# A change to a kernel

A Trainium2 kernel in raw Bass. Each change is traced through the code before it is run; then its result is given, and at the end why.

## The inputs

From the reference program:

~~~python
D_MODEL = 1024
BATCH = 1
SEQ = 256
DEPTH = 2
GRID_W = 64
CTX_LEN = 256
HEAD_DIM = 64
N_HEADS_A = 8
N_KV_A = 2
N_HEADS_B = 8
N_KV_B = 2
N_HEADS_N = 8
BRANCH_WIDTH = 8 * HEAD_DIM
N_BRANCHES = 3
Q_BLOCK = 128
WINDOW = 128
NA_ROWS = 8
NA_COLS = 16
ROPE_THETA = 10000.0
N_EXPERTS = 16
N_GROUPS = 4
EXPERTS_PER_GROUP = N_EXPERTS // N_GROUPS
TOP_K = 2
D_FF_EXPERT = 512
EPS = 1e-6
NEG_INF = -1e30
ATTN_SCALE = HEAD_DIM ** -0.5
IN_SPLITS = (N_HEADS_A * HEAD_DIM, N_KV_A * HEAD_DIM, N_KV_A * HEAD_DIM,
             N_HEADS_B * HEAD_DIM, N_KV_B * HEAD_DIM, N_KV_B * HEAD_DIM,
             N_HEADS_N * HEAD_DIM, N_HEADS_N * HEAD_DIM, N_HEADS_N * HEAD_DIM,
             N_BRANCHES * D_MODEL)
IN_COLS = sum(IN_SPLITS)
IN_OFFSETS = tuple(int(o) for o in np.cumsum(IN_SPLITS)[:-1])
kernel_name = 'hybrid_dit_parallel_attn_moe'
_drawn_inputs = setup_inputs
def setup_inputs(seed: int = 0) -> dict:
    key = jax.random.key(seed)
    ks = jax.random.split(key, 24)
    def nrm(k, shape, s):
        return jax.random.normal(k, shape, jnp.float32) * s
    return {
        'x': nrm(ks[0], (BATCH, SEQ, D_MODEL), 1.0),
        'c': nrm(ks[1], (BATCH, D_MODEL), 1.0),
        'ctx': nrm(ks[2], (BATCH, CTX_LEN, D_MODEL), 1.0),
        'c_ctx': nrm(ks[3], (D_MODEL,), 1.0),
        'w_mod': nrm(ks[4], (DEPTH, D_MODEL, 6 * D_MODEL), 0.5 * D_MODEL ** -0.5),
        'b_mod': nrm(ks[5], (DEPTH, 6 * D_MODEL), 0.02),
        'norm1': 1.0 + nrm(ks[6], (DEPTH, D_MODEL), 0.1),
        'norm2': 1.0 + nrm(ks[7], (DEPTH, D_MODEL), 0.1),
        'w_in': nrm(ks[8], (DEPTH, D_MODEL, IN_COLS), D_MODEL ** -0.5),
        'q_norm_a': 1.0 + nrm(ks[9], (DEPTH, HEAD_DIM), 0.1),
        'k_norm_a': 1.0 + nrm(ks[10], (DEPTH, HEAD_DIM), 0.1),
        'sink_b': nrm(ks[11], (DEPTH, N_HEADS_B), 1.0),
        'rpb_n': nrm(ks[12], (DEPTH, N_HEADS_N, 2 * NA_ROWS - 1, 2 * NA_COLS - 1), 0.5),
        'w_branch': nrm(ks[13], (DEPTH, N_BRANCHES, BRANCH_WIDTH, D_MODEL), BRANCH_WIDTH ** -0.5),
        'w_out': nrm(ks[14], (DEPTH, D_MODEL, D_MODEL), D_MODEL ** -0.5),
        'w_router': nrm(ks[15], (D_MODEL, N_EXPERTS), D_MODEL ** -0.5),
        'router_bias': nrm(ks[16], (N_EXPERTS,), 0.01),
        'w_e_gate': nrm(ks[17], (DEPTH, N_EXPERTS, D_MODEL, D_FF_EXPERT), D_MODEL ** -0.5),
        'w_e_up': nrm(ks[18], (DEPTH, N_EXPERTS, D_MODEL, D_FF_EXPERT), D_MODEL ** -0.5),
        'w_e_down': nrm(ks[19], (DEPTH, N_EXPERTS, D_FF_EXPERT, D_MODEL), D_FF_EXPERT ** -0.5),
        'final_norm': 1.0 + nrm(ks[20], (D_MODEL,), 0.1),
    }
def setup_inputs(seed=0):
    import zlib
    import numpy as np
    out = dict(_drawn_inputs(seed))
    spreads = {}
    factors = {'q_norm_a': 5.666, 'k_norm_a': 3.109, 'sink_b': 8.0}
    for name, (base, spread) in spreads.items():
        noise = np.random.default_rng([zlib.crc32(name.encode()), seed]).standard_normal(out[name].shape)
        drawn = base * np.exp(spread * noise) if base else spread * noise
        out[name] = jnp.asarray(drawn.astype(out[name].dtype))
    for name, factor in factors.items():
        out[name] = (out[name] * factor).astype(out[name].dtype)
    return out
~~~

## The kernel

This version passes the check below. Parts that the changes do not touch are left out, as marked.

~~~python
from contextlib import ExitStack
import concourse.bass as bass
from concourse import mybir
F32 = mybir.dt.float32
F16 = mybir.dt.float16
BF16 = mybir.dt.bfloat16
I32 = mybir.dt.int32
ALU = mybir.AluOpType
ACT = mybir.ActivationFunctionType
AX = mybir.AxisListType.X
P = 128
D = 1024
KD = D // P
L = 2
SEQ, CTX = 256, 256
NT = (SEQ + CTX) // P
NLAT = SEQ // P
DH = 64
H = 8
NB = 3
BW = H * DH
GRID_W = 64
CW = 512
NE = 16
NBIAS = 4
NPROB = 6
HALF = P // 2
HEAVY = (7, 2)
NG = 4
DFF = 512
CAP = P
PASS = NE * CAP
NMOD = 6 * D // CW
RING = (0, 1, 3, 4, 2, 5)
AHEAD = 3
H1_ROWS = (6, 7, 8, 9)
MOD_GAP = 8
MOD_BANK = (0, 1, 2, 3, 0, 1, 2, 3, 0, 1, 2, 3, 0, 4, 5, 0, 4, 5, 3, 4, 0, 1, 2, 3)
SLOTS = 6
UNIT = KD * CW
EPS = 1e-6
NEG = -1e30
A, B, N = range(NB)
Q_COL = (0, 768, 1536)
KV_COL = (512, 1280)
KN_COL, VN_COL, GATE_COL = 2048, 2560, 3072
T_IDENT = 0
T_ROPEC = T_IDENT + P
T_ROPES = T_ROPEC + NLAT * DH
T_IOTA = T_ROPES + NLAT * DH
T_RANK = T_IOTA + P
T_EBASE = T_RANK + NE
T_EPS = T_EBASE + NE
T_COLS = T_EPS + 1
M_BAND = 0
M_COLWIN = M_BAND + NLAT * CW
M_COLS = M_COLWIN + SEQ
H_PRE = 0
H_ONE = H_PRE + P
H_TOK = H_ONE + P
H_COLS = H_TOK + NT
def queries(l):
    return range(NT if l == 0 else NLAT)
def proj_units(l):
    nq = len(queries(l))
    return [("kvab", NT), ("qa", nq), ("qb", nq), ("kn", NT), ("vn", NT), ("qn", nq)]
def proj_jobs(l):
    return [(u, t) for u, n in proj_units(l) for t in range(n)]
def att_pairs(l):
    return [(b, t, j) for b in range(NB) for t in queries(l) for j in range(H // 2)]
def head(b, j, side):
    return 2 * j + side if b == N else 4 * side + j
NAT = [sum(sum(u != "vn" for u, _ in proj_jobs(x)) for x in range(l + 1)) for l in range(L)]
def biased(b, t):
    return b == B or (b == N and t < NLAT)
def merge_jobs(l):
    return [(n, half, t) for n in range(NB) for half in range(2) for t in queries(l)]
def before(jobs, l):
    return sum(len(jobs(x)) for x in range(l))
def full_rows(l, q):
    if q < 2:
        return True
    return q % 2 == 0 if l == 0 else q < 2 + HEAVY[l]
def first_row(l, q):
    return sum(CAP if full_rows(l, i) else HALF for i in range(q))
def fulls(n):
    return sum(full_rows(*divmod(i, NE)) for i in range(n))
def y_stores(l, q):
    return sum(1 if full_rows(*divmod(i, NE)) else 2 for i in range(NE * l + q + 1) if i % 2 == q % 2)
def stored_before(l, q):
    return y_stores(l, q) - (1 if full_rows(l, q) else 2)
def out_jobs(l):
    return [(t, half) for t in queries(l) for half in range(2)]
# ... lines 94 to 97 left out
    def put(key, slot, dmas):
        order.append((key, slot, last[slot]))
        total[slot] += 16 * dmas
        landed[key] = (slot, total[slot])
        last[slot] = key
# ... lines 103 to 109 left out
        first = SLOTS - len(names) % SLOTS if l == 0 else 0
# ... lines 111 to 118 left out
def build(nc, t_in, out):
    x, c, ctx_in, c_ctx = t_in["x"], t_in["c"], t_in["ctx"], t_in["c_ctx"]
    sections, landed, held = plan_units()
    mod_d = nc.dram_tensor("mod_d", [L, 2, 6 * D], F32, kind="Internal").ap()
    hs_d = [nc.dram_tensor(f"hs_d{l}", [first_row(l, NE) + (NT - 1) * PASS, D], F32, kind="Internal").ap() for l in range(L)]
    h2_d = [nc.dram_tensor(f"h2_d{l}", [len(queries(l)) * P, D], F32, kind="Internal").ap() for l in range(L)]
    y_d = [nc.dram_tensor(f"y_d{l}", [first_row(l, NE) + (NT - 1) * PASS, D], F32, kind="Internal").ap() for l in range(L)]
    with ExitStack() as es:
        def sb(name, shape, dt=F32):
            return es.enter_context(nc.sbuf_tensor(name + "_sb", shape, dt))
        def sem(name):
            return es.enter_context(nc.semaphore(name))
        ring = sb("ring", [P, SLOTS, KD, CW])
        X = sb("X", [P, NT, D])
        HT = sb("HT", [P, KD, NT * P])
        QR = sb("QR", [P, NB * 4 * NT * P])
        KR = sb("KR", [P, 6 * D])
        MB = sb("MB", [P, 4 * D])
        WK = sb("WK", [P, 2 * D])
        tab = sb("tab", [P, T_COLS])
# ... lines 139 to 149 left out
        hrs = sb("hrs", [P, H])
        cT = sb("cT", [P, KD, 2])
        mx = sb("mx", [P, NPROB])
        mx2 = sb("mx2", [P, NPROB])
# ... lines 154 to 166 left out
        flag = sb("flag", [P, 1], I32)
        bank = [es.enter_context(nc.psum_tensor(f"bank{i}", [P, CW], F32)) for i in range(8)]
        ident = tab[:, T_IDENT:T_IDENT + P]
        WR = [ring[:, s] for s in range(SLOTS)]
        wdown = [ring[:, s].rearrange("p a b -> p (a b)").rearrange("p (k n) -> p k n", k=4) for s in range(SLOTS)]
        qT = [QR[:, b * 4 * NT * P:(b + 1) * 4 * NT * P].rearrange("p (j n) -> p j n", j=4) for b in range(NB)]
        kT = [KR[:, 0:512].rearrange("p (j n) -> p j n", j=1), KR[:, 512:1024].rearrange("p (j n) -> p j n", j=1),
              KR[:, 1024:3072].rearrange("p (j n) -> p j n", j=4)]
        vAB = KR[:, 3072:4096].rearrange("p (t b n) -> p t b n", t=NT, b=2)
        vN = KR[:, 4096:6144].rearrange("p (t n) -> p t n", t=NT)
        Y = KR[:, 0:4096].rearrange("p (t n) -> p t n", t=NT)
        gout = KR[:, 4096:6144].rearrange("p (s n) -> p s n", s=2)
        modb = MB[:, :].rearrange("p (s a n) -> p s a n", s=2, a=2)
        r_sc, r_sel, r_key, r_o1, r_o2, r_pos = (
            MB[:, NT * NE * i:NT * NE * (i + 1)].rearrange("p (t e) -> p t e", t=NT) for i in range(6))
        r_o12 = MB[:, NT * NE * 3:NT * NE * 5].rearrange("p (k t e) -> p k t e", k=2, t=NT)
        r_pair = MB[:, 512:512 + NT * NG * 6].rearrange("p (g k) -> p g k", k=6)
        r_g, r_gk = (MB[:, 640 + NT * NG * i:640 + NT * NG * (i + 1)].rearrange("p (t g) -> p t g", t=NT)
                     for i in range(2))
        r_num, r_base, r_light, r_move, r_row, r_rank = (MB[:, 1024 + NE * i:1040 + NE * i] for i in range(6))
        r_more = MB[:, 1280:1280 + NE * NE].rearrange("p (a b) -> p a b", a=NE)
        r_two = MB[:, 1536:1536 + 2 * NT * NE].rearrange("p (k t e) -> p k t e", k=2, t=NT)
        slotf = MB[:, 704:704 + 2 * NT].rearrange("p (k t) -> p k t", k=2)
        nat = [MB[:, 512 * i:512 * i + 512] for i in range(2)]
        hn_a, rope1, rope2, hsq = (MB[:, 512 * i:512 * i + 512] for i in range(2, 6))
        sbank = [bank[0], bank[1], bank[2], bank[7]]
        bias = [WK[:, SEQ * i:SEQ * i + SEQ] for i in range(NBIAS)]
        probs = [MB[:, 520 * i:520 * i + CW + 1] for i in range(NPROB)]
        hn = [WK[:, D * i:D * i + D] for i in range(2)]
        PT = [WK[:, 1024 + 512 * i:1536 + 512 * i].rearrange("p (k q) -> p k q", k=4) for i in range(2)]
        sg = [WK[:, 512 * i:512 * i + 512] for i in range(2)]
        wtmp = [WK[:, 1024 + 512 * i:1536 + 512 * i] for i in range(2)]
        junk = [[MB[:, D * t:D * t + D] for t in range(NT)],
                [WK[:, D * (t % 2):D * (t % 2) + D] for t in range(NT)],
                [QR[:, 4 * D:5 * D], QR[:, 5 * D:6 * D], KR[:, 0:D], KR[:, D:2 * D]]]
        bmod = [QR[0:2, CW * j:CW * j + CW] for j in range(NMOD)] +\
               [QR[0:2, 4 * D + CW * j:4 * D + CW * j + CW] for j in range(4)] +\
               [KR[0:2, CW * j:CW * j + CW] for j in range(4)] + [WK[0:2, CW * j:CW * j + CW] for j in range(4)]
        nrow = [[KR[0:2, 2 * D:3 * D], KR[0:2, 0:D]], [KR[0:2, 2 * D:3 * D]] * 2]
        mrow = [KR[0:2, c0:c0 + CW] for c0 in (3 * D, 3 * D + CW, D, D + CW)]
        crow = X[0:2, 3, :]
        h2n = [QR[:, D * t:D * t + D] for t in range(NT)]
        hg = [QR[:, D * i:D * i + D] for i in range(2)]
        hgT = [QR[:, 2 * D + D * i:3 * D + D * i].rearrange("p (k n) -> p k n", k=KD) for i in range(2)]
        esg = QR[:, 4096:4608]
        ea = QR[:, 4608:5120]
# ... lines 213 to 250 left out
        exp_done = sem("exp_done")
        p_norm = sem("p_norm")
        pt_tr = sem("pt_tr")
        pt_copied = sem("pt_copied")
        pv_mm = sem("pv_mm")
        o_copied = sem("o_copied")
        gate_mm = sem("gate_mm")
        branch_mm = sem("branch_mm")
        sig_ready = sem("sig_ready")
        merged = sem("merged")
        y_tr = sem("y_tr")
        y_copied = sem("y_copied")
        out_mm = sem("out_mm")
        x_att = sem("x_att")
        router_mm = sem("router_mm")
        score_ready = sem("score_ready")
        sel_ready = sem("sel_ready")
        pos_mm = sem("pos_mm")
        slot_ready = sem("slot_ready")
        order_ready = sem("order_ready")
        rows_put = sem("rows_put")
        rows_set = sem("rows_set")
        flag_ready = sem("flag_ready")
        hg_in = [sem(f"hg_in{i}") for i in range(2)]
        hg_tr = sem("hg_tr")
        hgT_copied = sem("hgT_copied")
        eg_mm = sem("eg_mm")
        eu_mm = sem("eu_mm")
        silu_done = sem("silu_done")
        ea_ready = sem("ea_ready")
        ea_tr = sem("ea_tr")
        eaT_copied = sem("eaT_copied")
        ed_mm = sem("ed_mm")
        yd_lo = sem("yd_lo")
        yd_hi = sem("yd_hi")
        y_out = [sem(f"y_out{i}") for i in range(2)]
        ygat_in = [sem(f"ygat_in{t}") for t in range(NT)]
        x_moe = sem("x_moe")
        out_store = sem("out_store")
        sp = [{n: sem(f"sp{l}_{n}") for n in (
            "onehot", "idx_mm", "idx", "pad", "rows_in", "w_in", "hg_tr", "hgT", "up_mm", "silu", "a", "a_tr", "aT",
            "down_mm", "y", "stored", "step")} for l in range(L)]
        def releases(key):
# ... lines 294 to 315 left out
        def _(eng):
# ... lines 317 to 344 left out
            def expert_source(l, e, j):
                w = t_in[("w_e_gate", "w_e_up", "w_e_down")[j]]
                w = w[l, e] if isinstance(e, int) else w[l, bass.ds(e, 1)].rearrange("o k n -> (o k) n")
                return w.rearrange("(k p) n -> p k n", p=P)
            def load_expert(l, q, e, j):
                slot = 3 * (q % 2) + j
                if q < 2:
                    eng.wait_ge(*releases(held[l, slot][0]))
                else:
                    n = NE * l + q - 1
                    eng.wait_ge((eg_mm, eu_mm, ed_mm)[j], n * (2 if j == 2 else 1))
                dst = wdown[slot] if j == 2 else WR[slot]
                eng.dma_start(dst, expert_source(l, e, j)).then_inc(w_in_slot[slot], 16)
            def load_bias(l, n):
                t, h = divmod(n, H)
                for half in range(2):
                    r = 2 * t + half
                    dst = bias[n % NBIAS][GRID_W * half:GRID_W * half + GRID_W].rearrange("c (i k) -> c i k", i=4)
                    eng.dma_start(dst, t_in["rpb"][l, h, 7 - r:11 - r].rearrange("i c k -> c i k"))\
                        .then_inc(bias_in[n % NBIAS], 16)
            def load_biases(l):
                pairs = att_pairs(l)
                first = before(att_pairs, l) + pairs.index((N, 0, 0))
                eng.wait_ge(nat_copied, NAT[l])
                for n in range(NLAT * H):
                    if n >= NBIAS:
                        eng.wait_ge(nm_ready, 2 * first + n - NBIAS + 1)
                    load_bias(l, n)
            for l in range(L):
# ... lines 374 to 412 left out
        def _(eng):
            dma = eng.dma_start
            def load_bmod(l, dst, first):
                n = dst.shape[-1]
                dma(dst, t_in["b_mod"][l, CW * first:CW * first + n].unsqueeze(0).broadcast_to([2, n]))\
                    .then_inc(bmod_in[l], 16)
            def load_norm(l, i):
                dma(nrow[l][i], t_in[("norm1", "norm2")[i]][l].unsqueeze(0).broadcast_to([2, D]))\
                    .then_inc(bmod_in[l], 16)
            def store_mod(l, j):
                i = NMOD * l + j
                eng.wait_ge(mod_row, i + 1)
                dma(mod_d[l, :, CW * j:CW * j + CW], mrow[i % (2 if l else 4)]).then_inc(mod_store[i % 4], 16)
            def mod_stored(count):
                for i in range(4):
                    eng.wait_ge(mod_store[i], 4 * count)
            def load_modb(l, first):
                for s in range(2):
                    for a, part in ((0, first + 1), (1, first)):
                        dma(modb[:, s, a], mod_d[l, s, part * D:(part + 1) * D].unsqueeze(0).broadcast_to([P, D]))\
                            .then_inc(modb_in, 16)
# ... lines 434 to 443 left out
            dma(tabh[:, :], t_in["tabh"]).then_inc(const_in, 16)
            dma(sink[:, :, :], t_in["sink_b"].unsqueeze(0).broadcast_to([P, L, H])).then_inc(const_in, 16)
            dma(rbias[:, :], t_in["router_bias"].unsqueeze(0).broadcast_to([P, NE])).then_inc(const_in, 16)
            dma(wr[:, :, :], t_in["w_router"].rearrange("(k p) e -> p k e", p=P)).then_inc(const_in, 16)
            def load_gout(l, part):
                for s in range(2):
                    dma(gout[:, s], mod_d[l, s, part * D:(part + 1) * D].unsqueeze(0).broadcast_to([P, D]))\
                        .then_inc(gout_in, 16)
            for l in range(L):
                nq = len(queries(l))
                M0, M = before(att_pairs, l), len(att_pairs(l))
                for i, name in enumerate(("q_norm_a", "k_norm_a")):
                    dma(gq[:, i], t_in[name][l].unsqueeze(0).broadcast_to([P, DH])).then_inc(gq_in, 16)
                if l == 0:
                    eng.wait_ge(const_in, 80)
                eng.wait_ge(nat_copied, NAT[l])
                some = t_in["x"][:, 0:HALF].broadcast_to([first_row(l, NE) // HALF, HALF, D])
                dma(hs_d[l][0:first_row(l, NE)].rearrange("(c p) d -> c p d", p=HALF), some).then_inc(rows_set, 16)
                for n in range(NLAT * H):
# ... lines 463 to 474 left out
                    load_norm(1, 0)
                for t in range(nq):
                    eng.wait_ge(hn_ready, NT * (2 * l + 1) + t + 1)
                    dma(h2_d[l][P * t:P * t + P], h2n[t]).then_inc(h2_store[t % 2], 16)
                eng.wait_ge(x_att, before(out_jobs, l) + 2 * nq)
                load_gout(l, 5)
                if l == 0:
                    store_mod(1, 0)
                for i in range(2):
                    eng.wait_ge(h2_store[i], 8 * (NT * l + nq))
                eng.wait_ge(rows_set, 16 * (l + 1))
                eng.wait_ge(slot_ready, l + 1)
                for t in range(nq):
                    for k in range(2):
                        eng.indirect_dma_start(hs_d[l], bass.IndirectOffsetOnAxis(ap=slot_i[:, k, t:t + 1], axis=0),
                                               h2n[t], None).then_inc(rows_put, 16)
                eng.wait_ge(rows_put, 32 * (NT * l + nq))
                def load_rows(q):
                    n = NE * l + q
                    rows = CAP if full_rows(l, q) else HALF
                    if n >= 2:
                        eng.wait_ge(hg_tr, n - 1)
                    dma(hg[q % 2][0:rows], hs_d[l][first_row(l, q):first_row(l, q) + rows]).then_inc(hg_in[q % 2], 16)
                load_rows(0)
                load_rows(1)
                if l == 0:
                    for j in range(1, 5):
                        store_mod(1, j)
                    load_norm(1, 1)
                    for j in range(5, MOD_GAP):
                        store_mod(1, j)
                    eng.wait_ge(flag_ready, 1)
                    load_bmod(1, WK[0:2, 0:2 * D], MOD_GAP)
                    load_modb(1, 0)
                load_rows(2)
                for q in range(NE):
                    if q + 3 < NE:
                        load_rows(q + 3)
                    n = NE * l + q
                    eng.wait_ge(yd_lo, n + 1)
                    eng.wait_ge(yd_hi, fulls(n + 1))
                    if full_rows(l, q):
                        dma(y_d[l][first_row(l, q):first_row(l, q) + CAP], yd[q % 2]).then_inc(y_out[q % 2], 16)
                    else:
                        for half in range(2):
                            rows = slice(first_row(l, q), first_row(l, q) + HALF)
                            dma(y_d[l][rows, CW * half:CW * half + CW],
                                yd[q % 2][HALF * half:HALF * half + HALF, 0:CW]).then_inc(y_out[q % 2], 16)
                for i in range(2):
                    eng.wait_ge(y_out[i], 16 * y_stores(l, NE - 2 + i))
                def gather_outputs(table):
                    for t in range(nq):
                        for k in range(2):
                            eng.indirect_dma_start(ygat[t][k], None, table,
                                                   bass.IndirectOffsetOnAxis(ap=slot_i[:, k, t:t + 1], axis=0))\
                                .then_inc(ygat_in[t], 16)
# ... lines 531 to 550 left out
                if l == 0:
                    for j in range(MOD_GAP, NMOD):
                        store_mod(1, j)
            dma(modb[:, 0, 0], t_in["final_norm"].unsqueeze(0).broadcast_to([P, D])).then_inc(const_in, 16)
            for t in range(NLAT):
                eng.wait_ge(hn_ready, NT * 3 + NLAT + t + 1)
# ... lines 557 to 559 left out
        def _(eng):
            act = eng.activation
            eng.dma_start(crow[0:1], c).then_inc(c_in, 16)
            eng.dma_start(crow[1:2], c_ctx.unsqueeze(0)).then_inc(c_in, 16)
            eng.dma_start(tab[:, :], t_in["tab"]).then_inc(tab_in, 16)
            eng.wait_ge(cT_mm, 1)
            act(cT[:, :, :].rearrange("p k s -> p (k s)"), bank[7][:, 0:2 * KD], ACT.Silu).then_inc(cT_ready, 1)
            for t in range(NLAT):
                eng.dma_start(X[:, t], x[0, P * t:P * t + P]).then_inc(x_in, 16)
# ... lines 569 to 571 left out
            def norm_root(t, squares):
                nonlocal n_norm
                act(squares[t], X[:, t], ACT.Square, accum_out=ssq[:, t:t + 1]).then_inc(sq_done, 1)
                n_norm += 1
                eng.wait_ge(sq_done, n_norm)
                act(rms[:, t:t + 1], ssq[:, t:t + 1], ACT.Sqrt, bias=tab[:, T_EPS:T_EPS + 1], scale=1.0 / D)\
                    .then_inc(rms_done, 1)
            def copy_h(n, t):
                eng.wait_ge(h_tr, n + 1)
                for g in range(2):
                    src = bank[4 + 2 * (t % 2) + g][:, :].rearrange("p (k q) -> p k q", k=4)
                    act(HT[:, 4 * g:4 * g + 4, P * t:P * t + P], src, ACT.Copy).then_inc(h_copied, 1)
# ... lines 584 to 586 left out
            for l in range(L):
# ... lines 588 to 603 left out
                def copy_nat(u, t):
                    nonlocal n_nat
                    eng.wait_ge(nat_tr, n_nat + 1)
                    src = bank[4 + n_nat % 2][:, :].rearrange("p (j q) -> p j q", j=4)
                    cols = slice(P * t, P * t + P)
                    if u == "kvab":
                        dst = KR[:, 0:1024].rearrange("p (j n) -> p j n", j=2)[:, :, cols]
                        act(dst, src[:, 0:2], ACT.Copy).then_inc(nat_copied, 1)
                    else:
                        dst = kT[N] if u == "kn" else qT["abn".index(u[1])]
                        act(dst[:, :, cols], src, ACT.Copy).then_inc(nat_copied, 1)
                    n_nat += 1
# ... lines 616 to 698 left out
                def copy_hgT(q):
                    n = NE * l + q
                    eng.wait_ge(hg_tr, n + 1)
                    if n >= 2:
                        eng.wait_ge(eu_mm, n - 1)
                    if full_rows(l, q):
                        for g in range(2):
                            src = bank[6 + g][:, :].rearrange("p (k q) -> p k q", k=4)
                            act(hgT[q % 2][:, 4 * g:4 * g + 4], src, ACT.Copy).then_inc(hgT_copied, 1)
                    else:
                        src = bank[6][:, :].rearrange("p (k q) -> p k q", k=KD)
                        act(hgT[q % 2][:, :, 0:HALF], src, ACT.Copy).then_inc(hgT_copied, 1)
                def silu(q):
                    n = NE * l + q
                    eng.wait_ge(eg_mm, n + 1)
                    if n:
                        eng.wait_ge(ea_ready, n)
                    if full_rows(l, q):
                        act(esg, bank[0][:, :], ACT.Silu).then_inc(silu_done, 1)
                    else:
                        act(esg[0:HALF], bank[0][HALF:P, :], ACT.Silu).then_inc(silu_done, 1)
                def store_hi(q):
                    n = NE * l + q
                    if full_rows(l, q):
                        eng.wait_ge(ed_mm, 2 * n + 2)
                        if n >= 2:
                            eng.wait_ge(y_out[q % 2], 16 * stored_before(l, q))
                        act(yd[q % 2][:, CW:D], bank[5][:, :], ACT.Copy).then_inc(yd_hi, 1)
# ... lines 727 to 737 left out
                with eng.If(most > CAP):
# ... lines 739 to 741 left out
                    with eng.Fori(0, (NT - 1) * NE) as n:
                        eng.wait_ge(q["hg_tr"], n + 1)
                        for g in range(2):
                            src = bank[6 + g][:, :].rearrange("p (k q) -> p k q", k=4)
# ... lines 746 to 752 left out
        def _(eng):
            tt, ts, stt = eng.tensor_tensor, eng.tensor_scalar, eng.scalar_tensor_tensor
            steps = [0]
            def link(ins):
                ins.then_inc(dve_step, 1)
                steps[0] += 1
                eng.wait_ge(dve_step, steps[0])
# ... lines 760 to 779 left out
            def inverse_root(t):
                nonlocal n_norm
                n_norm += 1
                eng.wait_ge(rms_done, n_norm)
                link(eng.reciprocal(rstd[:, t:t + 1], rms[:, t:t + 1]))
            def modulated(t, dst):
                nonlocal n_hn
                s = 0 if t < NLAT else 1
                inverse_root(t)
                if n_hn >= 2:
                    eng.wait_ge(h_tr, n_hn - 1)
                link(stt(dst, X[:, t], rstd[:, t:t + 1], modb[:, s, 0], ALU.mult, ALU.mult))
                tt(dst, dst, modb[:, s, 1], ALU.add).then_inc(hn_ready, 1)
                n_hn += 1
# ... lines 794 to 802 left out
            for l in range(L):
                nq = len(queries(l))
                eng.wait_ge(gq_in, 32 * (l + 1))
                def heads(v, k):
                    return v.rearrange("p (h d) -> p h d", h=k)
# ... lines 808 to 834 left out
                def pair_view(v, source):
                    if source:
                        return v.rearrange("p (g j d) -> p g j d", g=2, j=4)
                    return v.rearrange("p (j g d) -> p g j d", g=2, j=4)
                def same_view(v, source):
                    return v
# ... lines 841 to 885 left out
                for s in range(M + 1):
                    if s < M:
# ... lines 888 to 892 left out
                        for side in range(2):
# ... lines 894 to 897 left out
                            if not biased(b, t):
                                eng.tensor_reduce(nm, bk[:, first:CW], AX, ALU.max, negate=True).then_inc(nm_ready, 1)
                                continue
                            dst, m1, m2 = probs[i], mx[:, i:i + 1], mx2[:, i:i + 1]
# ... lines 902 to 952 left out
                def bc(v, k):
                    return v.unsqueeze(2).broadcast_to([P, nq, k])
                R = [P, nq, NE]
                sc, sel, key, o1, o2, pos = (v[:, 0:nq] for v in (r_sc, r_sel, r_key, r_o1, r_o2, r_pos))
                rank = tab[:, T_RANK:T_RANK + NE].unsqueeze(1).broadcast_to(R)
                rank4 = tab[:, T_RANK:T_RANK + NG].unsqueeze(1).broadcast_to([P, nq, NG])
                eng.wait_ge(score_ready, l + 1)
                link(tt(sel, sc, rbias[:, :].unsqueeze(1).broadcast_to(R), ALU.add))
                g4 = sel.rearrange("p t (g e) -> p (t g) e", g=NG)
                pr = r_pair[:, 0:nq * NG]
# ... lines 963 to 967 left out
                link(eng.tensor_reduce(m, gs, AX, ALU.max))
                link(tt(gs, gs, bc(m, NG), ALU.is_equal))
                link(tt(gk, gs, rank4, ALU.mult))
                link(eng.tensor_reduce(m, gk, AX, ALU.max))
                link(tt(gs, gk, bc(m, NG), ALU.is_equal))
                link(ts(gk, gs, -1.0, -NEG, ALU.add, ALU.mult))
                def per_group(v):
                    return v.rearrange("p t g -> p (t g)").unsqueeze(2).broadcast_to([P, nq * NG, NG])
                link(tt(g4, g4, per_group(gs), ALU.mult))
                link(tt(g4, g4, per_group(gk), ALU.add))
                for k, o in enumerate((o1, o2)):
                    link(eng.tensor_reduce(m, sel, AX, ALU.max))
                    link(tt(o, sel, bc(m, NE), ALU.is_equal))
                    link(tt(key, o, rank, ALU.mult))
                    link(eng.tensor_reduce(m, key, AX, ALU.max))
                    link(tt(o, key, bc(m, NE), ALU.is_equal))
                    if k == 0:
                        link(stt(sel, o, 2 * NEG, sel, ALU.mult, ALU.add))
                link(tt(key, o1, o2, ALU.add))
                eng.tensor_copy(selh[:, 0:nq], key).then_inc(sel_ready, 1)
                if l == 0:
                    mod_rows(NMOD)
                def per_expert(v):
                    return v.unsqueeze(1).broadcast_to(R)
                ebase = tab[:, T_EBASE:T_EBASE + NE]
                first = bank[1][:, 0:nq * NE].rearrange("p (t e) -> p t e", t=nq)
                held_by = bank[1][:, nq * NE:nq * NE + NE]
                free = NE - 2
                more, rank_of = r_more[:, 0:free, 0:free], r_rank[:, 2:NE]
                square = [P, free, free]
                eng.tensor_copy(r_base[:, 0:2], ebase[:, 0:2])
                ts(r_light[:, 0:2], ebase[:, 0:2], 0.0, None, ALU.mult)
                eng.wait_ge(pos_mm, l + 1)
                link(stt(r_num, held_by, float(NE), tab[:, T_RANK:T_RANK + NE], ALU.mult, ALU.add))
                link(tt(more, r_num[:, 2:NE].unsqueeze(1).broadcast_to(square),
                        r_num[:, 2:NE].unsqueeze(2).broadcast_to(square), ALU.is_gt))
                link(eng.tensor_reduce(rank_of, more, AX, ALU.add))
                ts(r_light[:, 2:NE], rank_of, float(HEAVY[l]), None, ALU.is_ge)
                if l == 0:
                    pair = CAP + HALF
                    link(ts(r_base[:, 2:NE], rank_of, float(pair), 2.0 * CAP, ALU.mult, ALU.add))
                    link(stt(r_base[:, 2:NE], r_light[:, 2:NE], float(CAP - HEAVY[l] * pair), r_base[:, 2:NE],
                             ALU.mult, ALU.add))
                else:
                    ts(r_base[:, 2:NE], rank_of, float(CAP), 2.0 * CAP, ALU.mult, ALU.add)
                    link(ts(r_row[:, 2:NE], rank_of, float(HALF), 2.0 * CAP + HALF * HEAVY[l], ALU.mult, ALU.add))
                    link(tt(r_base[:, 2:NE], r_base[:, 2:NE], r_row[:, 2:NE], ALU.min))
                link(stt(pos, first, float(HALF), per_expert(r_light), ALU.is_ge, ALU.mult))
                link(stt(posm[:, 0:nq], pos, float(CAP - HALF), first, ALU.mult, ALU.add))
                if l == 0:
                    link(ts(r_row[:, 2:NE], rank_of, 2.0 * CAP, 2.0 * CAP, ALU.mult, ALU.add))
                    stt(r_row[:, 2:NE], r_light[:, 2:NE], -float((2 * HEAVY[l] - 1) * CAP), r_row[:, 2:NE],
                        ALU.mult, ALU.add)
                else:
                    ts(r_row[:, 2:NE], rank_of, float(CAP), 2.0 * CAP, ALU.mult, ALU.add)
                stt(r_move, ebase, float(first_row(l, NE) - PASS), r_base, ALU.add, ALU.subtract)
                link(ts(pos, posm[:, 0:nq], float(CAP), None, ALU.is_ge))
                for r in range(2, NT):
                    link(stt(pos, posm[:, 0:nq], float(CAP * r), pos, ALU.is_ge, ALU.add))
                v = r_key[:, 0:nq]
                link(stt(v, pos, float(PASS - CAP), posm[:, 0:nq], ALU.mult, ALU.add))
                link(stt(pos, pos, 0.5, per_expert(r_move), ALU.is_ge, ALU.mult))
                link(tt(v, v, pos, ALU.add))
                link(tt(v, v, per_expert(r_base), ALU.add))
                pick = [P, 2, nq, NE]
                link(tt(r_two[:, :, 0:nq], v.unsqueeze(1).broadcast_to(pick), r_o12[:, :, 0:nq], ALU.mult))
                link(eng.tensor_reduce(slotf[:, :, 0:nq], r_two[:, :, 0:nq], AX, ALU.add))
                eng.tensor_copy(slot_i[:, :, 0:nq], slotf[:, :, 0:nq]).then_inc(slot_ready, 1)
                link(tt(more, r_row[:, 2:NE].unsqueeze(1).broadcast_to(square),
                        ebase[:, 2:NE].unsqueeze(2).broadcast_to(square), ALU.is_equal))
                link(tt(more, more, ebase[:, 2:NE].unsqueeze(1).broadcast_to(square), ALU.mult))
                link(eng.tensor_reduce(r_num[:, 2:NE], more, AX, ALU.add))
                ts(order[:, 2:NE], r_num[:, 2:NE], 1.0 / CAP, None, ALU.mult).then_inc(order_ready, 1)
                link(stt(r_light, r_light, float(CAP - HALF), held_by, ALU.mult, ALU.add))
                link(eng.tensor_reduce(cnt[:, :], r_light, AX, ALU.max))
                link(tt(pos, o1, o2, ALU.add))
                link(stt(posm[:, 0:nq], posm[:, 0:nq], 1.0, pos, ALU.add, ALU.mult))
                link(ts(posm[:, 0:nq], posm[:, 0:nq], -1.0, None, ALU.add))
                link(tt(r_two[:, :, 0:nq], sc.unsqueeze(1).broadcast_to(pick), r_o12[:, :, 0:nq], ALU.mult))
                link(eng.tensor_reduce(r_w[:, 0:nq, :].rearrange("p t k -> p k t"), r_two[:, :, 0:nq], AX, ALU.add))
                link(tt(m, r_w[:, 0:nq, 0], r_w[:, 0:nq, 1], ALU.add))
# ... lines 1049 to 1055 left out
                def gated(q):
                    n = NE * l + q
                    eng.wait_ge(silu_done, n + 1)
                    eng.wait_ge(eu_mm, n + 1)
                    if n:
                        eng.wait_ge(ea_tr, n)
                    if full_rows(l, q):
                        tt(ea, esg, bank[1][:, :], ALU.mult).then_inc(ea_ready, 1)
                    else:
                        tt(ea[0:HALF], esg[0:HALF], bank[0][0:HALF, :], ALU.mult).then_inc(ea_ready, 1)
                def store_lo(q):
                    n = NE * l + q
                    eng.wait_ge(ed_mm, 2 * n + (1 if full_rows(l, q) else 2))
                    if n >= 2:
                        eng.wait_ge(y_out[q % 2], 16 * stored_before(l, q))
                    eng.tensor_copy(yd[q % 2][:, 0:CW], bank[4][:, :]).then_inc(yd_lo, 1)
                def copy_eaT(q):
                    n = NE * l + q
                    rows = P if full_rows(l, q) else HALF
                    eng.wait_ge(ea_tr, n + 1)
                    eng.tensor_copy(eaT[:, :, 0:rows], bank[2][:, 0:4 * rows].rearrange("p (k q) -> p k q", k=4))\
                        .then_inc(eaT_copied, 1)
# ... lines 1078 to 1110 left out
                def add_experts(t):
                    eng.wait_ge(ygat_in[t], 32 * (l + 1))
                    y0, y1 = ygat[t]
                    link(ts(y0, y0, r_w[:, t, 0:1], None, ALU.mult))
                    link(stt(y0, y1, r_w[:, t, 1:2], y0, ALU.mult, ALU.add))
                    link(tt(y0, y0, gout[:, 0 if t < NLAT else 1], ALU.mult))
                    tt(X[:, t], X[:, t], y0, ALU.add).then_inc(x_moe, 1)
                    eng.wait_ge(x_moe, NT * l + t + 1)
# ... lines 1119 to 1135 left out
            for t in range(NLAT):
                inverse_root(t)
                stt(hn[t], X[:, t], rstd[:, t:t + 1], modb[:, 0, 0], ALU.mult, ALU.mult).then_inc(hn_ready, 1)
        @block.tensor
        def _(eng):
            mm = eng.matmul
            def arrived(key):
                slot, n = landed[key]
                eng.wait_ge(w_in_slot[slot], n)
                return slot
# ... lines 1146 to 1153 left out
            def transposes(src, dst, count):
                for k in range(count):
                    ins = mm(dst[:, P * k:P * k + P], src[:, P * k:P * k + P], ident,
                             start=True, stop=True, is_transpose=True)
                return ins
            def transpose_h(t, src=hn):
                nonlocal n_h
                eng.wait_ge(hn_ready, n_h + 1)
                if n_h >= 2 and t >= 2:
                    eng.wait_ge(h_copied, 2 * (n_h - 1))
                for g in range(2):
                    ins = transposes(src[t % len(src)][:, CW * g:CW * g + CW], bank[4 + 2 * (t % 2) + g], 4)
                ins.then_inc(h_tr, 1)
                n_h += 1
            def modulation(i):
                slot, use = arrived(("mod", *divmod(i, NMOD))), MOD_BANK[i]
                before_it = [k for k in range(i) if MOD_BANK[k] == use]
                if before_it:
                    eng.wait_ge(mod_row, before_it[-1] + 1)
                for k in range(KD):
                    ins = mm(bank[use][0:2, :], cT[:, k, :], WR[slot][:, k], start=(k == 0), stop=(k == KD - 1))
                ins.then_inc(mod_mm, 1)
# ... lines 1176 to 1183 left out
            for l in range(L):
# ... lines 1185 to 1191 left out
                def transpose_nat(u):
                    nonlocal n_nat
                    eng.wait_ge(nat_ready, n_nat + 1)
                    if n_nat - n_nat0 >= 2:
                        eng.wait_ge(nat_copied, n_nat - 1)
                    transposes(nat[n_nat % 2], bank[4 + n_nat % 2], 2 if u == "kvab" else 4).then_inc(nat_tr, 1)
                    n_nat += 1
# ... lines 1199 to 1290 left out
                def router(t):
                    eng.wait_ge(h_copied, 2 * (NT * (2 * l + 1) + t + 1))
                    for k in range(KD):
                        ins = mm(bank[3][:, NE * t:NE * t + NE], HT[:, k, P * t:P * t + P], wr[:, k],
                                 start=(k == 0), stop=(k == KD - 1))
                    return ins
                for i, (t, half) in enumerate(out_jobs(l)):
                    slot = arrived((f"wo{half}", l))
                    eng.wait_ge(y_copied, 2 * (NT * l + t + 1))
                    if i >= 3:
                        eng.wait_ge(x_att, before(out_jobs, l) + i - 2)
                    for k in range(KD):
                        ins = mm(bank[i % 3][:, :], HT[:, k, P * t:P * t + P], WR[slot][:, k],
                                 start=(k == 0), stop=(k == KD - 1))
                    ins.then_inc(out_mm, 1)
                    if t and half:
                        eng.wait_ge(y_copied, 2 * (NT * l + nq))
                        transpose_h(t - 1, h2n)
                eng.wait_ge(const_in, 80)
                for t in range(nq - 1):
                    router(t)
                transpose_h(nq - 1, h2n)
                ins = router(nq - 1)
                eng.wait_ge(x_att, before(out_jobs, l) + 2 * nq)
# ... lines 1315 to 1319 left out
                for t in range(nq):
                    for t2 in range(t + 1):
                        mm(bank[1][:, NE * t:NE * t + NE], ones if t2 < t else tabh[:, H_PRE:H_PRE + P],
                           selh[:, t2], start=(t2 == 0), stop=(t2 == t))
                for t in range(nq):
                    ins = mm(bank[1][:, NE * nq:NE * nq + NE], ones, selh[:, t], start=(t == 0), stop=(t == nq - 1))
                ins.then_inc(pos_mm, 1)
                if l == 0:
                    for i in range(1, MOD_GAP):
                        modulation(NMOD + i)
                base = {s: held[l, s][1] for s in range(SLOTS)}
                def copies(n):
                    return n + fulls(n)
                def rows_of(src, q, dst, count):
                    if full_rows(l, q):
                        return transposes(src, dst, count)
                    for k in range(count):
                        ins = mm(dst[:, HALF * k:HALF * k + HALF], src[0:HALF, P * k:P * k + P],
                                 ident[0:HALF, 0:HALF], start=True, stop=True, is_transpose=True)
                    return ins
                def transpose_rows(q):
                    n = NE * l + q
                    eng.wait_ge(hg_in[q % 2], 16 * (n // 2 + 1))
                    if n:
                        eng.wait_ge(hgT_copied, copies(n))
                    if full_rows(l, q):
                        for g in range(2):
                            ins = transposes(hg[q % 2][:, CW * g:CW * g + CW], bank[6 + g], 4)
                    else:
                        ins = rows_of(hg[q % 2], q, bank[6], KD)
                    ins.then_inc(hg_tr, 1)
                def weights(q, j):
                    slot = 3 * (q % 2) + j
                    eng.wait_ge(w_in_slot[slot], base[slot] + 16 * (q // 2 + 1))
                    return slot
                def up_gate(q):
                    n = NE * l + q
                    eng.wait_ge(hgT_copied, copies(n + 1))
                    gate, up = weights(q, 0), None
                    if n:
                        eng.wait_ge(silu_done, n)
                        eng.wait_ge(ea_ready, n)
                    if full_rows(l, q):
                        for k in range(KD):
                            ins = mm(bank[0][:, :], hgT[q % 2][:, k], WR[gate][:, k], start=(k == 0),
                                     stop=(k == KD - 1))
                        ins.then_inc(eg_mm, 1)
                        up = weights(q, 1)
                        if q == 0:
                            eng.wait_ge(flag_ready, l + 1)
                        for k in range(KD):
                            ins = mm(bank[1][:, :], hgT[q % 2][:, k], WR[up][:, k], start=(k == 0),
                                     stop=(k == KD - 1))
                        ins.then_inc(eu_mm, 1)
                        return
                    up = weights(q, 1)
                    for k in range(KD):
                        for side, slot, done in ((1, gate, eg_mm), (0, up, eu_mm)):
                            ins = mm(bank[0][HALF * side:HALF * side + HALF, :], hgT[q % 2][:, k, 0:HALF],
                                     WR[slot][:, k], start=(k == 0), stop=(k == KD - 1))
                            if k == KD - 1:
                                ins.then_inc(done, 1)
                def down(q):
# ... lines 1383 to 1387 left out
                    if full_rows(l, q):
                        for half in range(2):
                            if half and n:
                                eng.wait_ge(yd_hi, fulls(n))
                            for k in range(4):
# ... lines 1393 to 1402 left out
                def transpose_a(q):
                    n = NE * l + q
                    eng.wait_ge(ea_ready, n + 1)
                    if n:
                        eng.wait_ge(eaT_copied, n)
                    rows_of(ea, q, bank[2], 4).then_inc(ea_tr, 1)
# ... lines 1409 to 1421 left out
                with eng.If(most > CAP):
# ... lines 1423 to 1425 left out
                    with eng.Fori(0, (NT - 1) * NE) as n:
# ... lines 1427 to 1432 left out
                        for g in range(2):
                            ins = transposes(hg[0][:, CW * g:CW * g + CW], bank[6 + g], 4)
                        ins.then_inc(q["hg_tr"], 1)
                        eng.wait_ge(q["hgT"], 2 * n + 2)
                        eng.wait_ge(q["w_in"], 48 * n + 48)
# ... lines 1438 to 1454 left out
def tables():
    import numpy as np
    tab = np.zeros((P, T_COLS), np.float32)
# ... lines 1458 to 1475 left out
    masks[:, M_COLWIN:M_COLWIN + SEQ] = np.tile(win, (1, 4))
# ... lines 1477 to 1485 left out
def kernel(**inputs):
# ... lines 1487 to 1495 left out
    t_in = {k: nc.dram_tensor(k, v.shape, mybir.dt.from_np(v.dtype), kind="ExternalInput").ap()
            for k, v in arrays.items()}
    out = nc.dram_tensor("out", (1, SEQ, D), F32, kind="ExternalOutput").ap()
# ... lines 1499 to 1501 left out
~~~

## The check

Each version is built for the chip and then run in the instruction-level simulator with its race detector on. The run must end, and the outputs must be finite and agree with the reference within bounds. A version can fail by a data race, a semaphore race, a deadlock, NaN or inf, wrong values, a read of memory that it has not written, or a refusal by the build. The simulator fills memory that was never written with NaN and refuses most reads of bytes that still belong to an earlier tile. The race detector takes semaphore waits and drains, with what follows from them, as order. Queue order serves between TensorE's matmuls and transposes, except in the row-tile case below; on another engine it does not order a compute instruction's write after an earlier compute instruction's read, whatever the distance. It also counts as data races, when nothing orders them, two engines on one PSUM bank and 32-partition quadrant, reads included; two matmuls from different row tiles of one tiling mode into one bank and quadrant; and two Pool instructions in which different Q7 cores both read or both write the same 16 partitions, the cores being counted from each operand's start partition. A wait on an engine's compute instruction covers its earlier compute instructions. Most reads of SBUF or PSUM bytes last written under another tensor's name are refused, padding included.

## Change 1, to the kernel above

~~~diff
--- before.py
+++ after.py
@@ -185,6 +185,8 @@
                      for i in range(2))
         r_num, r_base, r_light, r_move, r_row, r_rank = (MB[:, 1024 + NE * i:1040 + NE * i] for i in range(6))
         r_more = MB[:, 1280:1280 + NE * NE].rearrange("p (a b) -> p a b", a=NE)
+        pick01 = MB[:, 2 * D:2 * D + 2 * NLAT * P].rearrange("p (e t j) -> p e t j", e=2, t=NLAT)
+        r_pick = MB[:, 1792:1792 + 2 * NLAT].rearrange("p (t e) -> p t e", t=NLAT)
         r_two = MB[:, 1536:1536 + 2 * NT * NE].rearrange("p (k t e) -> p k t e", k=2, t=NT)
         slotf = MB[:, 704:704 + 2 * NT].rearrange("p (k t) -> p k t", k=2)
         nat = [MB[:, 512 * i:512 * i + 512] for i in range(2)]
@@ -269,6 +271,7 @@
         slot_ready = sem("slot_ready")
         order_ready = sem("order_ready")
         rows_put = sem("rows_put")
+        pick_ready = sem("pick_ready")
         rows_set = sem("rows_set")
         flag_ready = sem("flag_ready")
         hg_in = [sem(f"hg_in{i}") for i in range(2)]
@@ -493,11 +496,11 @@
                     n = NE * l + q
                     rows = CAP if full_rows(l, q) else HALF
                     if n >= 2:
-                        eng.wait_ge(hg_tr, n - 1)
+                        eng.wait_ge(hg_tr, n if l and q == 2 else n - 1)
                     dma(hg[q % 2][0:rows], hs_d[l][first_row(l, q):first_row(l, q) + rows]).then_inc(hg_in[q % 2], 16)
-                load_rows(0)
-                load_rows(1)
                 if l == 0:
+                    load_rows(0)
+                    load_rows(1)
                     for j in range(1, 5):
                         store_mod(1, j)
                     load_norm(1, 1)
@@ -998,6 +1001,13 @@
                 eng.tensor_copy(r_base[:, 0:2], ebase[:, 0:2])
                 ts(r_light[:, 0:2], ebase[:, 0:2], 0.0, None, ALU.mult)
                 eng.wait_ge(pos_mm, l + 1)
+                if l:
+                    link(stt(r_pick, first[:, :, 0:2], 1.0, key[:, :, 0:2], ALU.add, ALU.mult))
+                    for e in range(2):
+                        wide = [P, nq, P]
+                        stt(pick01[:, e], tab[:, T_IOTA:T_IOTA + P].unsqueeze(1).broadcast_to(wide), 1.0,
+                            r_pick[:, :, e].unsqueeze(2).broadcast_to(wide), ALU.add, ALU.is_equal)\
+                            .then_inc(pick_ready, 1)
                 link(stt(r_num, held_by, float(NE), tab[:, T_RANK:T_RANK + NE], ALU.mult, ALU.add))
                 link(tt(more, r_num[:, 2:NE].unsqueeze(1).broadcast_to(square),
                         r_num[:, 2:NE].unsqueeze(2).broadcast_to(square), ALU.is_gt))
@@ -1339,9 +1349,17 @@
                     return ins
                 def transpose_rows(q):
                     n = NE * l + q
-                    eng.wait_ge(hg_in[q % 2], 16 * (n // 2 + 1))
                     if n:
                         eng.wait_ge(hgT_copied, copies(n))
+                    if l and q < 2:
+                        eng.wait_ge(pick_ready, q + 1)
+                        for k in range(KD):
+                            for t in range(nq):
+                                ins = mm(bank[6 + k // 4][:, P * (k % 4):P * (k % 4) + P], h2n[t][:, P * k:P * k + P],
+                                         pick01[:, q, t], start=(t == 0), stop=(t == nq - 1))
+                        ins.then_inc(hg_tr, 1)
+                        return
+                    eng.wait_ge(hg_in[q % 2], 16 * (n // 2 + 1 - l))
                     if full_rows(l, q):
                         for g in range(2):
                             ins = transposes(hg[q % 2][:, CW * g:CW * g + CW], bank[6 + g], 4)
~~~

### Trace

1. Hunks, in order.
- New view `pick01`, MB columns 2048:2560, shape [P, e=2, t=2, j=128]; new view `r_pick`, MB 1792:1796, shape [P, t=2, e=2].
- New semaphore `pick_ready`.
- `load_rows`: the `hg_tr` wait becomes `n` for l=1, q=2. `load_rows(0)` and `load_rows(1)` run only for l=0, so `hg_in[0]` and `hg_in[1]` each get 16 less in layer 1.
- VectorE, l=1: writes `r_pick` from `first` (bank[1]) and `key`, then `pick01[:, 0]` and `pick01[:, 1]`, each with +1 on `pick_ready`.
- TensorE `transpose_rows`: for l=1, q<2, matmuls of `h2n[t]` by `pick01[:, q, t]` into bank[6] and bank[7]. The `hg_in` wait moves below and drops by l.

2. The `hg_in` counts. Layer 0 loads 8 times per buffer, giving 128. Layer 1 loads q=2..15, so `hg_in[0]` goes to 144 at q=2 and `hg_in[1]` to 144 at q=3. The wait `16 * (n // 2 + 1 - l)` gives 16·(9+1−1)=144 for n=18 and 144 for n=19. For n=31 it gives 16·15=240=128+7·16. The values match.

3. Can two DMAs be in flight on one `hg_in` semaphore? `load_rows(4)` waits `hg_tr >= 19`, the transpose of n=18, which waited for 144. Load q=2 follows layer 0's last load through `hg_tr >= 18`. One DMA per semaphore is open at a time.

4. Why the wait of 18 at q=2? `hg` is QR[0:D] and QR[D:2D], the same bytes as `h2n[0]` and `h2n[1]`. The new matmuls for n=16 and n=17 read both. `load_rows(2)` overwrites `h2n[0]` and waits `hg_tr >= 18`, the increment of n=17's last matmul. `load_rows(3)` overwrites `h2n[1]` and waits `n - 1` = 18. Both writes follow both selections. The scatter's reads of `h2n` close earlier on `eng.wait_ge(rows_put, 32 * (NT * l + nq))`.

5. Does `copy_hgT` overwrite an operand? `hgT[0]` is QR[2D:3D] and `hgT[1]` is QR[3D:4D], aliasing `h2n[2]` and `h2n[3]`. In layer 1 nq=2, so those are unused by the new matmuls.

6. Deadlock? TensorE n=16 waits `hgT_copied >= copies(16)`, met in layer 0, and `pick_ready >= 1`. VectorE raises that after `pos_mm >= 2`, which TensorE raises earlier in its stream. n=17 waits for `copy_hgT(0)`, which waits `hg_tr >= 17` and `eu_mm >= 15`. GpSimd blocks at `load_rows(2)` until 18, which needs nothing further from GpSimd provided TensorE issues `transpose_rows(1)` before `transpose_rows(2)` and before any second `down` needing a store. The driver loop is left out. `pick_ready` is raised only in layer 1, by 1 twice from one engine, and waited at 1 and 2.

7. The `r_pick` write. `first` has shape [P, 2, 16] and `key` holds `o1 + o2` from `link(tt(key, o1, o2, ALU.add))`. `key` (MB 128:192) is next rewritten as `v`, after several links that follow the new read. One input is in PSUM, one in SBUF, which is legal. Bank[1] is read after `eng.wait_ge(pos_mm, l + 1)`. MB 1792:1796 lies past `r_two` (1536:1664) and `r_more` (1280:1536).

8. Earlier users of those MB bytes. In layer 1 `modb` covers all of MB: `modb[:, 0, 1]` is 1024:2048 and `modb[:, 1, 0]` is 2048:3072. `modulated` reads `modb[:, 0, *]` on VectorE for t<2; the linked routing steps after it cover those reads, since a wait on an engine's compute instruction covers its earlier compute instructions. `modb[:, 1, 0]` is not read when nq=2, but `load_modb` writes it by DMA. Is that DMA ordered before the `pick01` write? All four DMAs share `modb_in`, so a sound wait needs the full count, which covers the s=1 pair too. That wait, and the use of `junk[0]`, are in left-out lines. `probs[3]` and `probs[4]` overlap 2048:2560 and belong to attention, which precedes `score_ready` through the out projection.

9. Neighbours on VectorE. `link(stt(r_pick, ...))` orders the write before both `pick01` instructions. These write 2048:2304 and 2304:2560, which are disjoint. The unlinked `r_base` and `r_light` writes before them touch 1040:1072 only. All operands start at partition 0; the broadcast patterns have three dims with zero steps on sources only.

10. Later writers of MB 2048:2560. The printed one is `dma(modb[:, 0, 0], final_norm)`, which writes 0:1024. `yd`, `ygat` and `eaT` are defined in left-out lines. Any printed write to them comes after `ed_mm`, `ea_tr` or `y_out`. `copy_eaT(0)` is the earliest; whether it aliases `pick01[:, 1]` before n=17 reads it cannot be seen.

11. Values. `first[p, t, e]` is the count of earlier tokens picking e; `tabh[:, H_PRE:...]` and `T_IOTA` come from `tables`, left out. For e<2, `r_light` is 0, so `posm = first`, and the slot is `first + r_base` with `r_base = ebase`. The row within the expert is therefore `first`. `r_pick = (first + 1) * key` is 0 for unselected tokens. `pick01[p, t, j] = (iota[j] + 1 == r_pick)`, which is 1 at j=`first` if iota is 0..127 along the free dim. The matmul gives `out[d, j] = Σ_t Σ_p h2n[t][p, 128k + d] · pick01[p, t, j]`, the transposed gathered rows, in the layout [k % 4, j] of bank 6 + k//4 that `copy_hgT` reads. Unfilled columns are 0, finite, where the old path held rows of `x`. Tokens with `first >= 128` match no column and go to the overflow rows as before. `full_rows(1, 0)` and `full_rows(1, 1)` are true.

12. PSUM flags. The loop has k outside and t inside. Group k=0 starts at t=0 and adds at t=1 in columns 0:128. Group k=1's `start` clears the bank's bits. The Trainium skill, PSUM — Partial Sum Buffer, states that this clears bits and leaves data, and harms only a group still open. Group k=0 is finished by then. Each group's own start sets the bits for its columns, so t=1 accumulates correctly.

13. Banks 6 and 7, with the waits removed. Skipping `hg_in` also drops the chain through `rows_put` and `slot_ready`, so n=16 starts earlier. Who read those banks last? `copy_h(t=1)` reads bank[6] and bank[7] on ScalarE. `router(1)` waits `h_copied >= 2·(12+1+1)` = 28, covering both copies, and it precedes `pos_mm`. VectorE meanwhile reads bank[1] only in the printed lines. For n=17, `copies(17)` covers both copies of n=16.

14. `h2n` visibility to TensorE: `transpose_h` waited `hn_ready` for both tiles. The `h2_store` and scatter DMAs only read. Both matmul operands are fp32 in SBUF with K=128, M=128, N=128, and the output is fp32 in PSUM.

15. Earlier `copy_hgT(0)` writes QR[2D:3D] sooner. Its last printed readers are `qT` and layer 0's `hgT`, covered by the attention chain and `eu_mm >= 15`. `up_gate(0)` writes bank[0] sooner; bank[1] still waits `flag_ready`. Bank[0]'s last reader for `out_jobs` is covered by the `x_att` wait.

16. Weighing. No printed line shows a fault. The riskiest new access is the DMA of `load_rows(2)` over `h2n[0]`, closed by `eng.wait_ge(hg_tr, n if l and q == 2 else n - 1)`. The remaining risk is an alias of `pick01` with left-out buffers. The version is expected to pass.

Verdict before the run: it passes the check (chance of passing: 77 in 100).

### Result

The version passed the check. It also gave the right result on a Trainium2 chip.

## Why change 1 passed

A near version failed with a data race:

~~~text
RaceCondition: Single-core race (core 0)
WRITE(QR_sb) without proper synchronization with prior op READ(QR_sb) which is PE instruction #3124, but this WRITE is only synchronized with PE instructions through #3107. The current op is SDMA packets on SWDGE queue 0 (qPoolDynamic) engines 0,1,2,3,4,5,6,7,8,9,10,11,12,13,14,15 (#132 on engine 0).
Prior Instruction I-9744 :  PE Matmult wait:S[pick_ready]>=2 out=[dt.float32@bank6_set:[[512, 128], [1, 128]]] in=[dt.float32@MB_sb_set+2304:[[4096, 128], [1, 128]], dt.float32@QR_sb_set:[[6144, 128], [1, 128]]] start_tensor_calc=True stop_tensor_calc=False tile_size=(128, 128) tile_position=(0, 0) 
[cut]
~~~

From that version to this one:

~~~diff
--- before.py
+++ after.py
@@ -497,5 +497,5 @@
                     rows = CAP if full_rows(l, q) else HALF
                     if n >= 2:
-                        eng.wait_ge(hg_tr, n - 1)
+                        eng.wait_ge(hg_tr, n if l and q == 2 else n - 1)
                     dma(hg[q % 2][0:rows], hs_d[l][first_row(l, q):first_row(l, q) + rows]).then_inc(hg_in[q % 2], 16)
                 if l == 0:
~~~

The exposed place is QR[0:D], which is both `hg[0]` and `h2n[0]`. In layer 1 the new selection matmuls for q=0 (n=16) and q=1 (n=17) each read `h2n[0]` and `h2n[1]`, while `load_rows(2)` (n=18) writes `hg[0]` by DMA. The rule comes from the check's text: a write after an earlier read on another engine needs semaphore waits or drains, with what follows from them, that cover that read.

`hg_tr` rises once per transpose, to 17 after n=16 and to 18 after n=17. `eng.wait_ge(hg_tr, n if l and q == 2 else n - 1)` waits for 18. `load_rows(3)` has n=19 and waits for 18 through `n - 1`.

The near version waited for 17. Its message names a WRITE(QR_sb) from the Pool DMA queue against a PE matmul with `wait:S[pick_ready]>=2`, output bank6, operands `MB_sb_set+2304` (`pick01[:, 1, 0]`, 2048+256) and QR at offset 0 (`h2n[0]`). That is the first matmul of q=1. The write is `load_rows(2)` of layer 1, the Pool DMA into `hg[0]` released at 17; its wait is the only thing that differs between the two versions.

In the kernel before the change, `n - 1` sufficed: transpose n=17 read only `hg[1]`. A chip run of the near version: not run.

The trace in hindsight. The forecast was right. Step 4 decided it: it found the alias of `hg` with `h2n` and the wait of 18. Steps 6, 8, 10 and 11 rested on left-out lines: the TensorE driver order, the `modb_in` wait, the placement of `eaT`, `yd` and `ygat`, and the contents of `T_IOTA` and `H_PRE`. The simulator pass shows no deadlock and no reported race on `pick01`; correct outputs support step 11's assumed tables.

To carry over. When a change makes an instruction read a buffer that aliases both halves of a double-buffered DMA destination, recount each refill's wait against the last new reader of those bytes, not the previous user of that slot.
